# A change to a kernel

A Trainium2 kernel in raw Bass. Each change is traced through the code before it is run; then its result is given, and at the end why.

## The inputs

From the reference program:

~~~python
D_MODEL = 1024
BATCH = 1
SEQ = 512
DEPTH = 1
CHUNK = 64
CONV_W = D_MODEL
CONV_A_K = 3
LRU_W = D_MODEL
LRU_HEADS = 8
LRU_BW = LRU_W // LRU_HEADS
CONV_B_K = 4
LRU_C = 8.0
D_FF = 4 * D_MODEL
N_MOD = 6
N_IN = 3 * CONV_W + 2 * LRU_W + 2 * D_MODEL
EPS = 1e-6
SPLITS = (CONV_W, 2 * CONV_W, 3 * CONV_W, 3 * CONV_W + LRU_W,
          3 * CONV_W + 2 * LRU_W, 3 * CONV_W + 2 * LRU_W + D_MODEL)
kernel_name = "hybrid_shortconv_rglru_sandwich_adaln"
_drawn_inputs = setup_inputs
def setup_inputs(seed: int = 0) -> dict:
    key = jax.random.key(seed)
    ks = jax.random.split(key, 24)
    L, D = DEPTH, D_MODEL
    f32 = jnp.float32
    def nrm(k, shape, scale):
        return jax.random.normal(k, shape, f32) * scale
    u = jax.random.uniform(ks[15], (L, LRU_W), f32, 0.9, 0.999)
    return {
        "x": nrm(ks[0], (BATCH, SEQ, D), 1.0),
        "c": nrm(ks[1], (BATCH, D), 1.0),
        "w_mod": nrm(ks[2], (L, D, N_MOD * D), 0.5 * D ** -0.5),
        "b_mod": nrm(ks[3], (L, N_MOD * D), 0.02),
        "g_pre_mix": 1.0 + nrm(ks[4], (L, D), 0.02),
        "g_post_mix": 1.0 + nrm(ks[5], (L, D), 0.02),
        "w_in": nrm(ks[6], (L, D, N_IN), D ** -0.5),
        "conv_a_w": nrm(ks[7], (L, CONV_A_K, CONV_W), CONV_A_K ** -0.5),
        "conv_a_b": nrm(ks[8], (L, CONV_W), 0.02),
        "w_a_out": nrm(ks[9], (L, CONV_W, D), CONV_W ** -0.5),
        "conv_b_w": nrm(ks[10], (L, CONV_B_K, LRU_W), CONV_B_K ** -0.5),
        "conv_b_b": nrm(ks[11], (L, LRU_W), 0.02),
        "w_gate_r": nrm(ks[12], (L, LRU_HEADS, LRU_BW, LRU_BW), LRU_BW ** -0.5),
        "b_gate_r": nrm(ks[13], (L, LRU_W), 0.02),
        "w_gate_i": nrm(ks[14], (L, LRU_HEADS, LRU_BW, LRU_BW), LRU_BW ** -0.5),
        "b_gate_i": nrm(ks[16], (L, LRU_W), 0.02),
        "lru_lambda": jnp.log(u) - jnp.log1p(-u),
        "w_b_out": nrm(ks[17], (L, LRU_W, D), LRU_W ** -0.5),
        "w_o": nrm(ks[18], (L, D, D), D ** -0.5),
        "g_pre_mlp": 1.0 + nrm(ks[19], (L, D), 0.02),
        "g_post_mlp": 1.0 + nrm(ks[20], (L, D), 0.02),
        "w_mlp_up": nrm(ks[21], (L, D, D_FF), D ** -0.5),
        "w_mlp_down": nrm(ks[22], (L, D_FF, D), D_FF ** -0.5),
    }
def setup_inputs(seed=0):
    import zlib
    import numpy as np
    out = dict(_drawn_inputs(seed))
    spreads = {}
    factors = {'g_pre_mix': 5.911,
     'g_post_mix': 8.0,
     'conv_a_b': 64.0,
     'conv_b_b': 64.0,
     'b_gate_r': 200.0,
     'b_gate_i': 200.0,
     'g_pre_mlp': 28.139,
     'g_post_mlp': 104.964}
    for name, (base, spread) in spreads.items():
        noise = np.random.default_rng([zlib.crc32(name.encode()), seed]).standard_normal(out[name].shape)
        drawn = base * np.exp(spread * noise) if base else spread * noise
        out[name] = __import__('jax').numpy.asarray(drawn.astype(out[name].dtype))
    for name, factor in factors.items():
        out[name] = (out[name] * factor).astype(out[name].dtype)
    return out
~~~

## The kernel

This version passes the check below. Parts that the changes do not touch are left out, as marked.

~~~python
import concourse.bass as bass
from concourse import mybir
from contextlib import ExitStack
def hybrid_layer_kernel(nc, x, c, w_mod, b_mod, g_pre_mix, g_post_mix, w_in, conv_a_w, conv_a_b,
                        w_a_out, conv_b_w, conv_b_b, w_gate_r, b_gate_r, w_gate_i, b_gate_i,
                        lru_lambda, w_b_out, w_o, g_pre_mlp, g_post_mlp, w_mlp_up, w_mlp_down, out):
    f32 = mybir.dt.float32
    f32r = mybir.dt.float32r
    ALU = mybir.AluOpType
    ACT = mybir.ActivationFunctionType
    AX = mybir.AxisListType
    ds = bass.ds
    P = 128
    SEQ, D = x.shape[1], x.shape[2]
    NB = D // P
    TB = SEQ // P
    FB = w_mlp_up.shape[2] // P
    HALF = D // 2
    KA, KB = conv_a_w.shape[1], conv_b_w.shape[1]
    EPS = 1e-6
    LRU_C = 8.0
    RING = 4
    U_MIX, U_GATE, U_BOUT, U_WO, U_UP = 0, 4 * NB, 8 * NB, 9 * NB, 10 * NB
    U_DOWN = U_UP + FB
    U_END = U_DOWN + FB
# ... lines 26 to 34 left out
    COL_B, COL_C, COL_V, COL_XB, COL_G, COL_UA, COL_UB = [j * D for j in range(7)]
    ctx = ExitStack()
    with ctx:
        def sem(name):
            return ctx.enter_context(nc.semaphore(name))
        def sb(name, shape, dt=f32):
            return ctx.enter_context(nc.sbuf_tensor(name, shape, dt))
# ... lines 42 to 45 left out
        s_mlp = sb("s_mlp", [P, NB])
        mcol = sb("mcol", [P, 4 * NB])
# ... lines 48 to 55 left out
        KIB = 1024
        ROW = SEQ * 4
# ... lines 58 to 61 left out
        arena = ctx.enter_context(nc.sbuf_tensor("arena", [P, arena_bytes // 4], f32))
        O_XS, O_HT, O_YA, O_YB, O_RING, O_RAW, O_HM, O_MB, O_MR, O_GS = [
            base + KIB * k for k in (0, 16, 48, 80, 112, 144, 160, 176, 192, 200)]
        def at(name, shape, off, dt=f32):
            return nc.alloc_sbuf_tensor_at(name, shape, dt, offset=off)
# ... lines 67 to 79 left out
        h2_hi = at("h2_hi", [P, NB, SEQ], O_YB, f32r)
        h2_lo = at("h2_lo", [P, NB, SEQ], O_YB + 16 * KIB, f32r)
# ... lines 82 to 84 left out
        xnt = at("xnt", [P, NB, SEQ], O_HM)
# ... lines 86 to 110 left out
        h2f = at("h2f", [P, NB, P], O_HM + 8 * KIB)
# ... lines 112 to 118 left out
        ps = ctx.enter_context(nc.psum_tensor("ps", [P, 8, HALF], f32))
        B_R, B_I, B_T0, B_T1 = 4, 5, 6, 7
        C_GX, C_GM, C_AW, C_AB, C_BW = 0, NB, 2 * NB, (2 + KA) * NB, (3 + KA) * NB
        C_BB = C_BW + KB * NB
        C_BR, C_BI, C_LAM = C_BB + NB, C_BB + 2 * NB, C_BB + 3 * NB
        C_BS, C_BC = C_LAM + NB, C_LAM + 2 * NB
        NCOL = C_BC + NB
# ... lines 126 to 180 left out
        xnt_ready = sem("xnt_ready")
        xnt_ready_dve = sem("xnt_ready_dve")
# ... lines 183 to 187 left out
        xc_tap = sem("xc_tap")
# ... lines 189 to 191 left out
        c_copied = sem("c_copied")
        cv_ready = sem("cv_ready")
        ca_tap = sem("ca_tap")
        ca_conv = sem("ca_conv")
        ya_f32 = sem("ya_f32")
# ... lines 197 to 210 left out
        gelu_ready = sem("gelu_ready")
# ... lines 212 to 214 left out
        siga_ready = sem("siga_ready")
        m_part = sem("m_part")
        sigb_ready = sem("sigb_ready")
        mod_acc = sem("mod_acc")
        mod_sum = sem("mod_sum")
        mod_copied = sem("mod_copied")
# ... lines 221 to 236 left out
        xn2_ready = sem("xn2_ready")
        xn2_tr = sem("xn2_tr")
        h2_f32 = sem("h2_f32")
        h2_hi_ready = sem("h2_hi_ready")
        h2_lo_ready = sem("h2_lo_ready")
        relu_ready = sem("relu_ready")
        hid_ready = sem("hid_ready")
# ... lines 244 to 255 left out
        SP_STEPS = 16
        WO_ORDER = [0, 1, RING, 2, RING + 1, 3, RING + 2, RING + 3]
        def wo_count(k):
            return split_count(U_WO) + WO_ORDER.index(k)
        def split_count(u):
            return u - RING + 1
        def wait(eng, semaphore, count):
            if not isinstance(count, int) or count > 0:
                eng.wait_ge(semaphore, count)
        def mm3(dst, l_hi, l_lo, r_hi, r_lo, first, last):
            nc.tensor.matmul(dst, l_hi, r_hi, start=first, stop=False)
            nc.tensor.matmul(dst, l_hi, r_lo, start=False, stop=False)
            return nc.tensor.matmul(dst, l_lo, r_hi, start=False, stop=last)
        def load_vectors(eng, some, semaphore):
            for off, rows in some:
                eng.dma_start(vrows[off:off + rows.shape[0], :], rows).then_inc(semaphore, 16)
# ... lines 272 to 274 left out
            def load_unit(u, slot, src):
                wait(sp_eng, w_lo_ready, split_count(u - RING))
                sp_eng.sem_inc(loads_begun, 1)
                dst = raw[:, slot, :]
                if len(src.shape) == 3:
                    dst = dst.rearrange("p (k n) -> p k n", k=NB)
                sp_eng.dma_start(dst, src).then_inc(raw_in[slot], 16)
            def load_gates(n):
                wait(sp_eng, g_lo_ready, n)
                sp_eng.dma_start(graw[:, 0, :], w_gate_r[0, ds(n, 1)].rearrange("a p j -> p (a j)")).then_inc(graw_in, 16)
                sp_eng.dma_start(graw[:, 1, :], w_gate_i[0, ds(n, 1)].rearrange("a p j -> p (a j)")).then_inc(graw_in, 16)
            def load_mod0(i):
                wait(sp_eng, mod0_acc, NB // 2 * (i - M0_BUFS + 1))
                ks = slice(i % 2 * NB // 2, (i % 2 + 1) * NB // 2)
                for a in range(2):
                    col = a * D + i // 2 * 2 * P
                    sp_eng.dma_start(mod0_raw[:, i % M0_BUFS, :, a, :],
                                     w_mod_v[:, ks, col:col + 2 * P]).then_inc(mod0_in[i % M0_BUFS], 16)
            def load_first_units(half, semaphore):
                ks = slice(half * NB // 2, (half + 1) * NB // 2)
                for j, col in enumerate((COL_XB, COL_C, COL_V, COL_B)):
                    sp_eng.dma_start(raw0[:, j, :].rearrange("p (k n) -> p k n", k=NB)[:, ks, :],
                                     w_in_v[:, ks, col:col + P]).then_inc(semaphore, 16)
# ... lines 298 to 327 left out
            def mod_and_next(n, nxt, nxt_cols):
                for j, (view, col) in enumerate(nxt_cols):
                    wait(sp_eng, mod_acc, 8 * n + 2 * j - 2)
                    sp_eng.sem_inc(loads_begun, 1)
                    sp_eng.dma_start(modraw[:, j % 2, :, :],
                                     w_mod_v[:, 2 * j:2 * j + 2, ds(2 * D + n * HALF, HALF)]).then_inc(modraw_in[j % 2], 16)
                    load_unit(U_GATE + 4 * n + 4 + j, j, view[:, :, ds(col + nxt * P, P)])
# ... lines 335 to 385 left out
        def _(act):
            A = nc.scalar.activation
            def split_hi(u, slot, u_free=None):
                if u_free is None:
                    u_free = 0 if isinstance(u, int) and u < 2 * RING else u - RING + 1
                wait(act, unit_done, u_free)
                act.wait_ge(raw_in[slot], 16 * (u // RING))
                A(w_hi[:, slot, :], raw[:, slot, :], ACT.Copy).then_inc(w_hi_ready, 1)
# ... lines 394 to 398 left out
            for t in range(TB):
                act.wait_ge(xr_in[t], 16)
                wait(act, x_sq, t)
                A(junk0[:, :], xs[:, t, :], ACT.Square, accum_out=stat[:, t:t + 1]).then_inc(x_sq, 1)
                act.wait_ge(x_sq, t + 1)
# ... lines 404 to 406 left out
            def first_units_hi(q):
                cs = slice(2 * q * P, 2 * (q + 1) * P)
                A(w0_hi[:, :, cs], raw0[:, :, cs], ACT.Copy).then_inc(w0_hi_ready, 1)
            act.wait_ge(x_tr, NB)
            for k in (NB - 1, 0, 1, 2, 3):
                A(xnt[:, k, :], ps[:, k, :], ACT.Copy).then_inc(xnt_ready, 1)
                if k == NB - 1:
                    act.wait_ge(raw0a_in, 16 * RING)
                    first_units_hi(0)
            act.wait_ge(xnt_ready, 5)
            for k in range(NB):
                act.wait_ge(col0_ready, 3 * (k // 2 + 1))
                if k == 4:
                    act.wait_ge(xnt_ready_dve, 3)
                A(xnt[:, k, :], xnt[:, k, :], ACT.Identity, scale=s_mix[:, k:k + 1], bias=mcol[:, k:k + 1]).then_inc(h_f32, 1)
                act.wait_ge(h_f32, k + 1)
                A(ht_hi[:, k, :], xnt[:, k, :], ACT.Copy).then_inc(h_hi, 1)
                if k == 0:
                    split_hi(RING, 0)
# ... lines 426 to 430 left out
            def split_gates(n):
                wait(act, gates_done, n)
                act.wait_ge(graw_in, 32 * (n + 1))
                A(g_hi[:, :, :], graw[:, :, :], ACT.Copy).then_inc(g_hi_ready, 1)
            def recurrence(n):
                act.wait_ge(gates_done, n + 1)
                A(r_t[:, :], ps[:, B_R, :], ACT.Sigmoid, bias=cols[:, ds(C_BR + n, 1)]).then_inc(r_ready, 1)
                A(i_t[:, :], ps[:, B_I, :], ACT.Sigmoid, bias=cols[:, ds(C_BI + n, 1)]).then_inc(i_ready, 1)
                act.wait_ge(r_ready, n + 1)
                A(t_t[:, :], r_t[:, :], ACT.Tanh, scale=k_pos[:, ds(n, 1)]).then_inc(t_ready, 1)
                A(a_t[:, :], r_t[:, :], ACT.Exp, scale=k_neg[:, ds(n, 1)]).then_inc(a_ready, 1)
                act.wait_ge(a_ready, n + 1)
                A(q_t[:, :], a_t[:, :], ACT.Square).then_inc(q_ready, 1)
            def recurrence_root(n):
                act.wait_ge(q2_ready, n + 1)
                A(q_t[:, :], q_t[:, :], ACT.Sqrt).then_inc(mult_ready, 1)
            def mix(n, after_xb, splits, xb_bank=0):
                act.wait_ge(unit_done, 4 * n + 1)
                wait(act, xc_conv, 3 * n)
                A(xbp[:, KB - 1:], ps[:, xb_bank, :], ACT.Copy).then_inc(xb_copied, 1)
                wait(act, ix_ready, n)
                A(xc[:, :], ps[:, xb_bank, :], ACT.Identity, scale=cols[:, ds(C_BW + (KB - 1) * NB + n, 1)],
                  bias=cols[:, ds(C_BB + n, 1)]).then_inc(xc_tap, 1)
                first = isinstance(n, int) and n == 0
                if first:
                    act.wait_ge(unit_done, 2)
                    A(c_sb[:, :], ps[:, 1, :], ACT.Copy).then_inc(c_copied, 1)
                if splits[0] is not None:
                    split_hi(splits[0], splits[0] % RING if isinstance(n, int) else 0)
                after_xb()
                wait(act, gates_done, n)
                act.wait_ge(xc_conv, 3 * (n + 1))
                A(xc_hi[:, :], xc[:, :], ACT.Copy).then_inc(xc_hi_ready, 1)
                split_gates(n)
                if not first:
                    act.wait_ge(unit_done, 4 * n + 2)
                    wait(act, cv_ready, n)
                    A(c_sb[:, :], ps[:, 1, :], ACT.Copy).then_inc(c_copied, 1)
                if splits[1] is not None:
                    split_hi(splits[1], splits[1] % RING if isinstance(n, int) else 1)
                act.wait_ge(cv_ready, n + 1)
                wait(act, ya_lo_ready, n)
                A(ca[:, :], cvp[:, KA - 1:], ACT.Identity, scale=cols[:, ds(C_AW + (KA - 1) * NB + n, 1)],
                  bias=cols[:, ds(C_AB + n, 1)]).then_inc(ca_tap, 1)
                if splits[2] is not None:
                    split_hi(splits[2], splits[2] % RING if isinstance(n, int) else 2)
                act.wait_ge(ya_f32, n + 1)
                A(ya_hi[:, ds(n, 1), :], ca[:, None, :], ACT.Copy).then_inc(ya_hi_ready, 1)
                if splits[3] is not None:
                    split_hi(splits[3], splits[3] % RING if isinstance(n, int) else 3)
# ... lines 481 to 483 left out
            recurrence(0)
            mix(1, lambda: recurrence_root(0), (None,) + tuple(2 * RING + j for j in range(1, RING)), B_T0)
            with act.Fori(2, NB) as n:
                recurrence(n - 1)
                mix(n, lambda: recurrence_root(n - 1), tuple(4 * n + RING + j for j in range(RING)))
            recurrence(NB - 1)
            def mod_columns(n):
                act.wait_ge(mod_sum, n + 1)
                A(modb[:, ds(n * HALF, HALF)], ps[:, B_T0, :], ACT.Copy).then_inc(mod_copied, 1)
            def gate(n, after_u_a):
                act.wait_ge(unit_done, U_GATE + 4 * n + 1)
                wait(act, yb_lo_ready, n)
                A(gel[:, :], ps[:, 0, :], ACT.Gelu_apprx_tanh).then_inc(gelu_ready, 1)
                split_hi(U_GATE + 4 * n + 4, 0)
                act.wait_ge(unit_done, U_GATE + 4 * n + 2)
                wait(act, m_part, n)
                A(sig_a[:, :], ps[:, 1, :], ACT.Sigmoid).then_inc(siga_ready, 1)
                split_hi(U_GATE + 4 * n + 5, 1)
                act.wait_ge(yb_f32, n + 1)
                A(yb_hi[:, ds(n, 1), :], gel[:, None, :], ACT.Copy).then_inc(yb_hi_ready, 1)
                split_hi(U_GATE + 4 * n + 6, 2)
                after_u_a()
                act.wait_ge(unit_done, U_GATE + 4 * n + 4)
                A(sig_b[:, ds(n, 1), :], ps[:, 3:4, :], ACT.Sigmoid).then_inc(sigb_ready, 1)
                split_hi(U_GATE + 4 * n + 7, 3)
# ... lines 509 to 514 left out
            def w_o_hi(k):
                j = k % RING
                if k >= RING:
                    act.wait_ge(unit_done, U_BOUT + k + 1)
                act.wait_ge(raw_in[j], 16 * ((U_WO + k) // RING))
                A((wo2_hi if k < RING else w_hi)[:, j, :], raw[:, j, :], ACT.Copy).then_inc(w_hi_ready, 1)
# ... lines 521 to 530 left out
            def y_squares(t):
                if t < TB - 1:
                    act.wait_ge(y_done, t + 1)
                else:
                    act.wait_ge(unit_done, U_UP)
                for h in range(2):
                    A(junk[:, h * HALF:(h + 1) * HALF], ps[:, 2 * (t % 2) + h, :], ACT.Square,
                      accum_out=ysum[:, 2 * t + h:2 * t + h + 1]).then_inc(y_sq, 1)
                act.wait_ge(y_sq, 3 * t + 1)
                A(ysum[:, 2 * TB + t:2 * TB + t + 1], ysum[:, 2 * t:2 * t + 1], ACT.Identity, scale=1.0 / D,
                  bias=eps_t[:, 0:1]).then_inc(y_sq, 1)
                act.wait_ge(y_sq, 3 * t + 3)
                A(stat[:, 12:13], ysum[:, 2 * t + 1:2 * t + 2], ACT.Sqrt, scale=1.0 / D,
                  bias=ysum[:, 2 * TB + t:2 * TB + t + 1]).then_inc(y_sqrt, 1)
            def up_split_hi(j):
                split_hi(U_UP + j, j, U_WO + j + 1)
            for t in range(TB):
                y_squares(t)
                if t == TB - 1:
                    up_split_hi(2)
                act.wait_ge(x1_ready, t + 1)
                A(junk[:, :], xs[:, t, :], ACT.Square, accum_out=stat[:, t:t + 1]).then_inc(x1_sq, 1)
                act.wait_ge(x1_sq, t + 1)
                A(stat[:, 13:14], stat[:, t:t + 1], ACT.Sqrt, scale=1.0 / D, bias=eps_t[:, 0:1]).then_inc(x1_sqrt, 1)
                if t == TB - 2:
                    up_split_hi(0)
                    up_split_hi(1)
                if t == TB - 1:
                    up_split_hi(3)
                act.wait_ge(xn2_tr, t + 1)
                wait(act, h2_lo_ready, t)
                for k in range(NB):
                    A(h2f[:, k, :], ps[:, B_R + k // 4 + 2 * (t % 2), (k % 4) * P:(k % 4 + 1) * P], ACT.Identity,
                      scale=s_mlp[:, k:k + 1], bias=mcol[:, 2 * NB + k:2 * NB + k + 1]).then_inc(h2_f32, 1)
                act.wait_ge(h2_f32, NB * (t + 1))
                A(h2_hi[:, :, t * P:(t + 1) * P], h2f[:, :, :], ACT.Copy).then_inc(h2_hi_ready, 1)
            def up(n, j):
                act.wait_ge(unit_done, U_UP + n + 1)
                wait(act, hid_ready, n - 1)
                A(relu_t[:, j % 2, :], ps[:, j, :], ACT.Relu).then_inc(relu_ready, 1)
                split_hi(U_UP + n + RING, j)
            def hidden_hi(n, j):
                if not isinstance(n, int):
                    act.wait_ge(unit_done, U_DOWN + n - RING + 1)
                act.wait_ge(hid_ready, n + 1)
                A(hd_hi[:, ds(j, 1), :], hid[:, ds(n, 1), :], ACT.Copy).then_inc(hd_hi_ready, 1)
            for n in range(2):
                up(n, n)
# ... lines 579 to 601 left out
        def _(dve):
            V = nc.vector
            def f(t):
                return t.bitcast(f32)
            def split_lo(u, slot):
                dve.wait_ge(w_hi_ready, split_count(u))
                V.tensor_tensor(w_lo[:, slot, :], raw[:, slot, :], f(w_hi[:, slot, :]), ALU.subtract).then_inc(w_lo_ready, 1)
# ... lines 609 to 636 left out
            def mod0_steps(i, steps=range(NB // 2), softplus_from=None):
                if i >= NB:
                    return
                if steps.start == 0:
                    dve.wait_ge(mod0_in[i % M0_BUFS], 32 * (i // M0_BUFS + 1))
                acc = mod0[:, :, i // 2 * 2 * P:(i // 2 + 1) * 2 * P]
                for m in steps:
                    k = i % 2 * NB // 2 + m
                    part = mod0_raw[:, i % M0_BUFS, m, :, :]
                    if k == 0:
                        V.tensor_scalar(acc, part, c_act[:, 0:1], None, ALU.mult).then_inc(mod0_acc, 1)
                    else:
                        dve.wait_ge(mod0_acc, i // 2 * NB + k)
                        V.scalar_tensor_tensor(acc, part, c_act[:, k:k + 1], acc, ALU.mult, ALU.add).then_inc(mod0_acc, 1)
                    if softplus_from is not None and softplus_from < SP_STEPS:
                        softplus_step(softplus_from + m)
# ... lines 653 to 656 left out
            V.scalar_tensor_tensor(sp[:, 0, :], cols[:, C_LAM:C_LAM + NB], -1.0, cols[:, C_LAM:C_LAM + NB],
                                   ALU.mult, ALU.min).then_inc(sp_step, 1)
            V.tensor_scalar(cols[:, C_BC:C_BC + NB], cols[:, C_BC:C_BC + NB], 1.0, None, ALU.add).then_inc(cols_ready, 1)
            for t in range(TB):
                dve.wait_ge(x_sqrt, t + 1)
                V.reciprocal(stat[:, 8 + t:9 + t], stat[:, 4 + t:5 + t]).then_inc(x_rstd, 1)
                dve.wait_ge(x_rstd, t + 1)
                V.tensor_scalar(xs[:, t, :], xs[:, t, :], stat[:, 8 + t:9 + t], None, ALU.mult).then_inc(x_norm, 1)
            mod0_steps(1)
            dve.wait_ge(x_tr, NB)
            for k in (6, 4, 5):
                V.tensor_copy(xnt[:, k, :], ps[:, k, :]).then_inc(xnt_ready_dve, 1)
            dve.wait_ge(cols_ready, 2)
            for p in range(NB // 2):
                if p > 0:
                    mod0_steps(2 * p + 2, range(0, 2), softplus_from=8 * p)
                dve.wait_ge(mod0_sum, p + 1)
                k = 2 * p
                V.tensor_tensor(mcol[:, k:k + 2], ps[:, B_T1, k:k + 2], cols[:, C_BS + k:C_BS + k + 2], ALU.add).then_inc(col0_ready, 1)
                for k in (2 * p, 2 * p + 1):
                    V.scalar_tensor_tensor(s_mix[:, k:k + 1], ps[:, B_T1, NB + k:NB + k + 1], cols[:, C_BC + k:C_BC + k + 1],
                                           cols[:, C_GX + k:C_GX + k + 1], ALU.add, ALU.mult).then_inc(col0_ready, 1)
                mod0_steps(2 * p + 2, range(0 if p == 0 else 2, 4), softplus_from=8 * p)
                for k in (2 * p, 2 * p + 1):
                    if k % 2 == 1:
                        mod0_steps(2 * p + 3, softplus_from=8 * p + 4)
                    dve.wait_ge(h_hi, k + 1)
                    V.tensor_tensor(ht_lo[:, k, :], xnt[:, k, :], f(ht_hi[:, k, :]), ALU.subtract).then_inc(h_lo, 1)
                    if k == 0:
                        split_lo(RING, 0)
            split_lo(RING + 1, 1)
            dve.wait_ge(sp_step, SP_STEPS + 1)
            def diagonal_product(src, count):
                wait(dve, diag_step, 2 * count)
                V.tensor_tensor(picked, src.rearrange("p (b j) -> p b j", j=P),
                                ident[:, None, :].to_broadcast([P, HALF // P, P]), ALU.mult).then_inc(diag_step, 1)
            def diagonal_sum(dst, count):
                dve.wait_ge(diag_step, 2 * count + 1)
                V.tensor_reduce(dst, picked, AX.X, ALU.add).then_inc(diag_step, 1)
            def recurrence_gates(n):
                dve.wait_ge(i_ready, n + 1)
                V.tensor_tensor(i_t[:, :], i_t[:, :], xc[:, :], ALU.mult).then_inc(ix_ready, 1)
                dve.wait_ge(q_ready, n + 1)
                V.scalar_tensor_tensor(q_t[:, :], q_t[:, :], 1.0, t_t[:, :], ALU.add, ALU.mult).then_inc(q2_ready, 1)
            def recurrence_scan(n):
                dve.wait_ge(mult_ready, n + 1)
                dve.wait_ge(ix_ready, n + 1)
                V.tensor_tensor(i_t[:, :], i_t[:, :], q_t[:, :], ALU.mult).then_inc(bx_ready, 1)
                dve.wait_ge(bx_ready, n + 1)
                V.tensor_tensor_scan(hm[:, ds(n, 1), :].rearrange("p a n -> p (a n)"), a_t[:, :], i_t[:, :], 0.0, ALU.mult, ALU.add).then_inc(scan_ready, 1)
            def mix(n, after_conv, splits):
                first = isinstance(n, int) and n == 0
                if first:
                    dve.wait_ge(unit_done, 3)
                    dve.wait_ge(c_copied, 1)
                    V.tensor_tensor(cvp[:, KA - 1:], c_sb[:, :], ps[:, 2, :], ALU.mult).then_inc(cv_ready, 1)
                dve.wait_ge(xc_tap, n + 1)
                for k in range(KB - 1):
                    wait(dve, xc_conv, 3 * n + k)
                    V.scalar_tensor_tensor(xc[:, :], xbp[:, k:k + SEQ], cols[:, ds(C_BW + k * NB + n, 1)], xc[:, :],
                                           ALU.mult, ALU.add).then_inc(xc_conv, 1)
                if splits[0] is not None:
                    split_lo(splits[0], splits[0] % RING if isinstance(n, int) else 0)
                after_conv()
                dve.wait_ge(xc_hi_ready, n + 1)
                wait(dve, gates_done, n)
                V.tensor_tensor(xc_lo[:, :], xc[:, :], f(xc_hi[:, :]), ALU.subtract).then_inc(xc_lo_ready, 1)
                dve.wait_ge(g_hi_ready, n + 1)
                V.tensor_tensor(g_lo[:, :, :], graw[:, :, :], f(g_hi[:, :, :]), ALU.subtract).then_inc(g_lo_ready, 1)
                if splits[1] is not None:
                    split_lo(splits[1], splits[1] % RING if isinstance(n, int) else 1)
                if not first:
                    dve.wait_ge(unit_done, 4 * n + 3)
                    dve.wait_ge(c_copied, n + 1)
                    wait(dve, ca_tap, n)
                    V.tensor_tensor(cvp[:, KA - 1:], c_sb[:, :], ps[:, 2, :], ALU.mult).then_inc(cv_ready, 1)
                if splits[2] is not None:
                    split_lo(splits[2], splits[2] % RING if isinstance(n, int) else 2)
                dve.wait_ge(ca_tap, n + 1)
                for k in range(KA - 1):
                    wait(dve, ca_conv, 2 * n + k)
                    V.scalar_tensor_tensor(ca[:, :], cvp[:, k:k + SEQ], cols[:, ds(C_AW + k * NB + n, 1)], ca[:, :],
                                           ALU.mult, ALU.add).then_inc(ca_conv, 1)
                dve.wait_ge(unit_done, 4 * n + 4)
                dve.wait_ge(ca_conv, 2 * (n + 1))
                V.tensor_tensor(ca[:, :], ca[:, :], ps[:, 3, :], ALU.mult).then_inc(ya_f32, 1)
                dve.wait_ge(ya_hi_ready, n + 1)
                V.tensor_tensor(ya_lo[:, ds(n, 1), :], ca[:, None, :], f(ya_hi[:, ds(n, 1), :]), ALU.subtract).then_inc(ya_lo_ready, 1)
                if splits[3] is not None:
                    split_lo(splits[3], splits[3] % RING if isinstance(n, int) else 3)
            mix(0, lambda: None, (RING + 2, RING + 3, RING + 4, None))
            recurrence_gates(0)
            mix(1, lambda: recurrence_scan(0), (None,) + tuple(2 * RING + j for j in range(1, RING)))
            with dve.Fori(2, NB) as n:
                recurrence_gates(n - 1)
                mix(n, lambda: recurrence_scan(n - 1), tuple(4 * n + RING + j for j in range(RING)))
            recurrence_gates(NB - 1)
            recurrence_scan(NB - 1)
            dve.wait_ge(bmod_in, 16)
            def gate(n):
                def mod_chunk(j):
                    dve.wait_ge(modraw_in[j % 2], 16 * (2 * n + j // 2 + 1))
                    for a in range(2):
                        wait(dve, mod_acc, 8 * n + 2 * j + a)
                        V.scalar_tensor_tensor(modb[:, ds(n * HALF, HALF)], modraw[:, j % 2, a, :],
                                               c_act[:, 2 * j + a:2 * j + a + 1], modb[:, ds(n * HALF, HALF)],
                                               ALU.mult, ALU.add).then_inc(mod_acc, 1)
                mod_chunk(0)
                dve.wait_ge(gelu_ready, n + 1)
                dve.wait_ge(scan_ready, n + 1)
                V.tensor_tensor(gel[:, None, :], gel[:, None, :], hm[:, ds(n, 1), :], ALU.mult).then_inc(yb_f32, 1)
                split_lo(U_GATE + 4 * n + 4, 0)
                mod_chunk(1)
                split_lo(U_GATE + 4 * n + 5, 1)
                dve.wait_ge(yb_hi_ready, n + 1)
                V.tensor_tensor(yb_lo[:, ds(n, 1), :], gel[:, None, :], f(yb_hi[:, ds(n, 1), :]), ALU.subtract).then_inc(yb_lo_ready, 1)
                mod_chunk(2)
                dve.wait_ge(unit_done, U_GATE + 4 * n + 3)
                dve.wait_ge(siga_ready, n + 1)
                V.tensor_tensor(hm[:, ds(n, 1), :], sig_a[:, None, :], ps[:, 2:3, :], ALU.mult).then_inc(m_part, 1)
                split_lo(U_GATE + 4 * n + 6, 2)
                mod_chunk(3)
                split_lo(U_GATE + 4 * n + 7, 3)
# ... lines 780 to 782 left out
            def w_o_lo(k):
                j = k % RING
                dve.wait_ge(w_hi_ready, wo_count(k))
                hi, lo = (wo2_hi, wo2_lo) if k < RING else (w_hi, w_lo)
                V.tensor_tensor(lo[:, j, :], raw[:, j, :], f(hi[:, j, :]), ALU.subtract).then_inc(w_lo_ready, 1)
# ... lines 788 to 816 left out
            for t in range(TB):
# ... lines 818 to 824 left out
                dve.wait_ge(y_gained, 2 * t + 2)
                dve.wait_ge(xr_in[t], 32)
                V.scalar_tensor_tensor(xs[:, t, :], y1[:, :], stat[:, 14:15], xs[:, t, :], ALU.mult, ALU.add).then_inc(x1_ready, 1)
                if t == TB - 1:
                    split_lo(U_UP + 2, 2)
                dve.wait_ge(x1_sqrt, t + 1)
                V.reciprocal(stat[:, 15:16], stat[:, 13:14]).then_inc(x1_rstd, 1)
                dve.wait_ge(x1_rstd, t + 1)
                wait(dve, xn2_tr, t)
                V.tensor_scalar(xn2[:, :], xs[:, t, :], stat[:, 15:16], None, ALU.mult).then_inc(xn2_ready, 1)
                if t == TB - 2:
                    split_lo(U_UP, 0)
                    split_lo(U_UP + 1, 1)
                if t == TB - 1:
                    split_lo(U_UP + 3, 3)
                dve.wait_ge(h2_hi_ready, t + 1)
                V.tensor_tensor(h2_lo[:, :, t * P:(t + 1) * P], h2f[:, :, :], f(h2_hi[:, :, t * P:(t + 1) * P]),
                                ALU.subtract).then_inc(h2_lo_ready, 1)
            V.tensor_tensor(modb[:, 3 * D:4 * D], modb[:, 3 * D:4 * D], g_bc[:, 1, :], ALU.mult).then_inc(gm_ready, 1)
            def up(n, j):
                dve.wait_ge(relu_ready, n + 1)
                r = relu_t[:, j % 2:j % 2 + 1, :]
                V.tensor_tensor(hid[:, ds(n, 1), :], r, r, ALU.mult).then_inc(hid_ready, 1)
                split_lo(U_UP + n + RING, j)
            def hidden_lo(n, j):
                dve.wait_ge(hd_hi_ready, n + 1)
                V.tensor_tensor(hd_lo[:, ds(j, 1), :], hid[:, ds(n, 1), :], f(hd_hi[:, ds(j, 1), :]),
                                ALU.subtract).then_inc(hd_lo_ready, 1)
            for n in range(2):
                up(n, n)
# ... lines 855 to 882 left out
        def _(pe):
            def column_unit(u, slot, r_hi, r_lo, bank):
                pe.wait_ge(w_lo_ready, split_count(u))
                for k in range(NB):
                    last = mm3(ps[:, bank, :], w_hi[:, slot, k * P:(k + 1) * P], w_lo[:, slot, k * P:(k + 1) * P],
                               r_hi[:, k, :], r_lo[:, k, :], k == 0, k == NB - 1)
                last.then_inc(unit_done, 1)
# ... lines 890 to 904 left out
            def mod0_columns(p):
                pe.wait_ge(mod0_acc, NB * (p + 1))
                for j in (2 * p, 2 * p + 1):
                    for a in range(2):
                        last = nc.tensor.matmul(ps[:, B_T1, a * NB + j:a * NB + j + 1], mod0[:, a, j * P:(j + 1) * P],
                                                ones[:, 0:1], start=True, stop=True)
                last.then_inc(mod0_sum, 1)
            pe.wait_ge(xnt_ready, 1)
            pe.wait_ge(const_ready, 3)
            mod0_columns(0)
            pe.wait_ge(xnt_ready, 5)
            for k in range(NB):
                if k % 2 == 0:
                    pe.wait_ge(w0_lo_ready, k // 2 + 1)
                pe.wait_ge(h_lo, k + 1)
                ks = slice(k * P, (k + 1) * P)
                for j in range(RING + 1):
                    if k == 0 and j == RING:
                        pe.wait_ge(xnt_ready_dve, 1)
                        pe.wait_ge(w_lo_ready, split_count(RING))
                    if k % 2 == 1 and j == 0 and k + 1 < NB:
                        mod0_columns((k + 1) // 2)
                    bank, wh, wl = (j, w0_hi[:, j, ks], w0_lo[:, j, ks]) if j < RING else (B_T0, w_hi[:, 0, ks], w_lo[:, 0, ks])
                    last = mm3(ps[:, bank, :], wh, wl, ht_hi[:, k, :], ht_lo[:, k, :], k == 0, k == NB - 1)
                    if k == NB - 1:
                        last.then_inc(unit_done, 1)
            def gates(n):
                pe.wait_ge(xc_lo_ready, n + 1)
                pe.wait_ge(g_lo_ready, n + 1)
                wait(pe, r_ready, n)
                mm3(ps[:, B_R, :], g_hi[:, 0, :], g_lo[:, 0, :], xc_hi[:, :], xc_lo[:, :], True, True)
                wait(pe, i_ready, n)
                mm3(ps[:, B_I, :], g_hi[:, 1, :], g_lo[:, 1, :], xc_hi[:, :], xc_lo[:, :], True, True).then_inc(gates_done, 1)
            def mix(n, after_xb, after_c):
                if not isinstance(n, int):
                    pe.wait_ge(xc_tap, n)
                    column_unit(4 * n, 0, ht_hi, ht_lo, 0)
                    after_xb()
                pe.wait_ge(c_copied, n)
                column_unit(4 * n + 1, 1, ht_hi, ht_lo, 1)
                after_c()
                pe.wait_ge(cv_ready, n)
                column_unit(4 * n + 2, 2, ht_hi, ht_lo, 2)
                pe.wait_ge(ya_f32, n)
                column_unit(4 * n + 3, 3, ht_hi, ht_lo, 3)
            mix(1, lambda: None, lambda: gates(0))
            with pe.Fori(2, NB) as n:
                mix(n, lambda: gates(n - 1), lambda: None)
            gates(NB - 1)
            def gate(n, bank_sems, before, between):
                u = U_GATE + 4 * n
                pe.wait_ge(bank_sems[0], n + before)
                column_unit(u, 0, ht_hi, ht_lo, 0)
                pe.wait_ge(bank_sems[1], n + before)
                column_unit(u + 1, 1, ht_hi, ht_lo, 1)
                between()
                pe.wait_ge(bank_sems[2], n + before)
                pe.wait_ge(ya_lo_ready, NB)
                column_unit(u + 2, 2, ya_hi, ya_lo, 2)
                pe.wait_ge(bank_sems[3], n + before)
                column_unit(u + 3, 3, ht_hi, ht_lo, 3)
            def mod_columns(n):
                pe.wait_ge(mod_acc, 8 * (n + 1))
                if not isinstance(n, int):
                    wait(pe, mod_copied, n)
                nc.tensor.matmul(ps[:, B_T0, :], ones[:, :], modb[:, ds(n * HALF, HALF)], start=True, stop=True).then_inc(mod_sum, 1)
            gate(0, (xc_tap, c_copied, cv_ready, ya_f32), NB, lambda: None)
            with pe.Fori(1, NB) as n:
                gate(n, (gelu_ready, siga_ready, m_part, sigb_ready), 0, lambda: mod_columns(n - 1))
            pe.wait_ge(yb_lo_ready, NB)
            for bank_sem in (gelu_ready, siga_ready, m_part, sigb_ready):
                pe.wait_ge(bank_sem, NB)
            for j in range(RING):
                column_unit(U_BOUT + j, j, yb_hi, yb_lo, j)
                if j == 0:
                    mod_columns(NB - 1)
# ... lines 981 to 984 left out
            TR_AFTER = 5
            def transposes(t):
                pe.wait_ge(xn2_ready, t + 1)
                if t >= 2:
                    pe.wait_ge(h2_f32, NB * (t - 1))
                for k in range(NB):
                    last = nc.tensor.transpose(ps[:, B_R + k // 4 + 2 * (t % 2), (k % 4) * P:(k % 4 + 1) * P],
                                               xn2[:, k * P:(k + 1) * P], ident[:, :])
                last.then_inc(xn2_tr, 1)
            for t in range(TB):
                if t < 2:
# ... lines 996 to 1014 left out
            def up_first(j, tokens):
                pe.wait_ge(w_lo_ready, split_count(U_UP + j))
                for k in range(NB):
                    last = mm3(ps[:, j, tokens], w_hi[:, j, k * P:(k + 1) * P], w_lo[:, j, k * P:(k + 1) * P],
                               h2_hi[:, k, tokens], h2_lo[:, k, tokens], k == 0, k == NB - 1)
                if tokens.start > 0:
                    last.then_inc(unit_done, 1)
            first, second = slice(0, SEQ // 2), slice(SEQ // 2, SEQ)
            pe.wait_ge(h2_lo_ready, TB // 2)
            up_first(0, first)
            up_first(1, first)
            pe.wait_ge(y_gained, 2 * TB)
            up_first(2, first)
            transposes(TB - 1)
            up_first(3, first)
            pe.wait_ge(h2_lo_ready, TB)
            for j in range(RING):
                up_first(j, second)
            with pe.Fori(1, FB // RING) as q:
# ... lines 1034 to 1036 left out
            def down(slot, t, first, last, halves=range(2)):
                for h in halves:
                    cs = slice(h * HALF, (h + 1) * HALF)
                    mm = mm3(ps[:, 2 * t + h, :], hd_hi[:, slot, t * P:(t + 1) * P], hd_lo[:, slot, t * P:(t + 1) * P],
                             w_hi[:, slot, cs], w_lo[:, slot, cs], first, last)
                return mm
            def split_ready(n):
                pe.wait_ge(hd_lo_ready, n + 1)
                pe.wait_ge(w_lo_ready, split_count(U_DOWN + n))
# ... lines 1046 to 1074 left out
_INS = ['x', 'c', 'w_mod', 'b_mod', 'g_pre_mix', 'g_post_mix', 'w_in', 'conv_a_w', 'conv_a_b',
        'w_a_out', 'conv_b_w', 'conv_b_b', 'w_gate_r', 'b_gate_r', 'w_gate_i', 'b_gate_i',
        'lru_lambda', 'w_b_out', 'w_o', 'g_pre_mlp', 'g_post_mlp', 'w_mlp_up', 'w_mlp_down']
_OUTS = [((1, 512, 1024), 'float32')]
def kernel(**inputs):
# ... lines 1080 to 1085 left out
    for name in _INS:
        a = _np.ascontiguousarray(inputs[name])
        arrays[f"in_{name}_dram"] = a
        args.append(nc.dram_tensor(f"in_{name}_dram", a.shape, _mybir.dt.from_np(a.dtype), kind="ExternalInput").ap())
    for i, (shape, dtype) in enumerate(_OUTS):
        dt = _mybir.dt.from_np(_np.dtype(dtype))
        args.append(nc.dram_tensor(f"out_{i}_dram", shape, dt, kind="ExternalOutput").ap())
# ... lines 1093 to 1096 left out
~~~

## The check

Each version is built for the chip and then run in the instruction-level simulator with its race detector on. The run must end, and the outputs must be finite and agree with the reference within bounds. A version can fail by a data race, a semaphore race, a deadlock, NaN or inf, wrong values, a read of memory that it has not written, or a refusal by the build. The simulator fills memory that was never written with NaN and refuses most reads of bytes that still belong to an earlier tile. The race detector takes semaphore waits and drains, with what follows from them, as order. Queue order serves between TensorE's matmuls and transposes, except in the row-tile case below; on another engine it does not order a compute instruction's write after an earlier compute instruction's read, whatever the distance. It also counts as data races, when nothing orders them, two engines on one PSUM bank and 32-partition quadrant, reads included; two matmuls from different row tiles of one tiling mode into one bank and quadrant; and two Pool instructions in which different Q7 cores both read or both write the same 16 partitions, the cores being counted from each operand's start partition. A wait on an engine's compute instruction covers its earlier compute instructions. Most reads of SBUF or PSUM bytes last written under another tensor's name are refused, padding included.

## Change 1, to the kernel above

~~~diff
--- before.py
+++ after.py
@@ -237,6 +237,7 @@
         xn2_ready = sem("xn2_ready")
         xn2_tr = sem("xn2_tr")
         h2_f32 = sem("h2_f32")
+        h2_f32_dve = sem("h2_f32_dve")
         h2_hi_ready = sem("h2_hi_ready")
         h2_lo_ready = sem("h2_lo_ready")
         relu_ready = sem("relu_ready")
@@ -408,16 +409,16 @@
                 cs = slice(2 * q * P, 2 * (q + 1) * P)
                 A(w0_hi[:, :, cs], raw0[:, :, cs], ACT.Copy).then_inc(w0_hi_ready, 1)
             act.wait_ge(x_tr, NB)
-            for k in (NB - 1, 0, 1, 2, 3):
+            for k in (NB - 1, 0, 1, 2):
                 A(xnt[:, k, :], ps[:, k, :], ACT.Copy).then_inc(xnt_ready, 1)
-                if k == NB - 1:
+                if k == 1:
                     act.wait_ge(raw0a_in, 16 * RING)
                     first_units_hi(0)
-            act.wait_ge(xnt_ready, 5)
+            act.wait_ge(xnt_ready, 4)
             for k in range(NB):
                 act.wait_ge(col0_ready, 3 * (k // 2 + 1))
-                if k == 4:
-                    act.wait_ge(xnt_ready_dve, 3)
+                if k == 3:
+                    act.wait_ge(xnt_ready_dve, 4)
                 A(xnt[:, k, :], xnt[:, k, :], ACT.Identity, scale=s_mix[:, k:k + 1], bias=mcol[:, k:k + 1]).then_inc(h_f32, 1)
                 act.wait_ge(h_f32, k + 1)
                 A(ht_hi[:, k, :], xnt[:, k, :], ACT.Copy).then_inc(h_hi, 1)
@@ -484,8 +485,9 @@
             recurrence(0)
             mix(1, lambda: recurrence_root(0), (None,) + tuple(2 * RING + j for j in range(1, RING)), B_T0)
             with act.Fori(2, NB) as n:
+                split_hi(4 * n + RING, 0)
                 recurrence(n - 1)
-                mix(n, lambda: recurrence_root(n - 1), tuple(4 * n + RING + j for j in range(RING)))
+                mix(n, lambda: recurrence_root(n - 1), (None,) + tuple(4 * n + RING + j for j in range(1, RING)))
             recurrence(NB - 1)
             def mod_columns(n):
                 act.wait_ge(mod_sum, n + 1)
@@ -546,24 +548,26 @@
                 split_hi(U_UP + j, j, U_WO + j + 1)
             for t in range(TB):
                 y_squares(t)
+                if t == TB - 2:
+                    up_split_hi(0)
                 if t == TB - 1:
-                    up_split_hi(2)
+                    up_split_hi(3)
                 act.wait_ge(x1_ready, t + 1)
                 A(junk[:, :], xs[:, t, :], ACT.Square, accum_out=stat[:, t:t + 1]).then_inc(x1_sq, 1)
                 act.wait_ge(x1_sq, t + 1)
                 A(stat[:, 13:14], stat[:, t:t + 1], ACT.Sqrt, scale=1.0 / D, bias=eps_t[:, 0:1]).then_inc(x1_sqrt, 1)
                 if t == TB - 2:
-                    up_split_hi(0)
                     up_split_hi(1)
-                if t == TB - 1:
-                    up_split_hi(3)
+                    up_split_hi(2)
                 act.wait_ge(xn2_tr, t + 1)
-                wait(act, h2_lo_ready, t)
-                for k in range(NB):
-                    A(h2f[:, k, :], ps[:, B_R + k // 4 + 2 * (t % 2), (k % 4) * P:(k % 4 + 1) * P], ACT.Identity,
+                wait(act, h2_lo_ready, 2 * t)
+                for k in range(NB // 2):
+                    A(h2f[:, k, :], ps[:, B_R + 2 * (t % 2), k * P:(k + 1) * P], ACT.Identity,
                       scale=s_mlp[:, k:k + 1], bias=mcol[:, 2 * NB + k:2 * NB + k + 1]).then_inc(h2_f32, 1)
-                act.wait_ge(h2_f32, NB * (t + 1))
-                A(h2_hi[:, :, t * P:(t + 1) * P], h2f[:, :, :], ACT.Copy).then_inc(h2_hi_ready, 1)
+                for part, semaphore in enumerate((h2_f32, h2_f32_dve)):
+                    act.wait_ge(semaphore, NB // 2 * (t + 1))
+                    ks = slice(part * NB // 2, (part + 1) * NB // 2)
+                    A(h2_hi[:, ks, t * P:(t + 1) * P], h2f[:, ks, :], ACT.Copy).then_inc(h2_hi_ready, 1)
             def up(n, j):
                 act.wait_ge(unit_done, U_UP + n + 1)
                 wait(act, hid_ready, n - 1)
@@ -664,8 +668,10 @@
                 V.tensor_scalar(xs[:, t, :], xs[:, t, :], stat[:, 8 + t:9 + t], None, ALU.mult).then_inc(x_norm, 1)
             mod0_steps(1)
             dve.wait_ge(x_tr, NB)
-            for k in (6, 4, 5):
-                V.tensor_copy(xnt[:, k, :], ps[:, k, :]).then_inc(xnt_ready_dve, 1)
+            def evacuate(banks):
+                for k in banks:
+                    V.tensor_copy(xnt[:, k, :], ps[:, k, :]).then_inc(xnt_ready_dve, 1)
+            evacuate((3, 6))
             dve.wait_ge(cols_ready, 2)
             for p in range(NB // 2):
                 if p > 0:
@@ -676,8 +682,13 @@
                 for k in (2 * p, 2 * p + 1):
                     V.scalar_tensor_tensor(s_mix[:, k:k + 1], ps[:, B_T1, NB + k:NB + k + 1], cols[:, C_BC + k:C_BC + k + 1],
                                            cols[:, C_GX + k:C_GX + k + 1], ALU.add, ALU.mult).then_inc(col0_ready, 1)
-                mod0_steps(2 * p + 2, range(0 if p == 0 else 2, 4), softplus_from=8 * p)
+                if p == 0:
+                    evacuate((4, 5))
+                else:
+                    mod0_steps(2 * p + 2, range(2, 4), softplus_from=8 * p)
                 for k in (2 * p, 2 * p + 1):
+                    if k == 1:
+                        mod0_steps(2, softplus_from=0)
                     if k % 2 == 1:
                         mod0_steps(2 * p + 3, softplus_from=8 * p + 4)
                     dve.wait_ge(h_hi, k + 1)
@@ -748,8 +759,9 @@
             recurrence_gates(0)
             mix(1, lambda: recurrence_scan(0), (None,) + tuple(2 * RING + j for j in range(1, RING)))
             with dve.Fori(2, NB) as n:
+                split_lo(4 * n + RING, 0)
                 recurrence_gates(n - 1)
-                mix(n, lambda: recurrence_scan(n - 1), tuple(4 * n + RING + j for j in range(RING)))
+                mix(n, lambda: recurrence_scan(n - 1), (None,) + tuple(4 * n + RING + j for j in range(1, RING)))
             recurrence_gates(NB - 1)
             recurrence_scan(NB - 1)
             dve.wait_ge(bmod_in, 16)
@@ -825,21 +837,28 @@
                 dve.wait_ge(y_gained, 2 * t + 2)
                 dve.wait_ge(xr_in[t], 32)
                 V.scalar_tensor_tensor(xs[:, t, :], y1[:, :], stat[:, 14:15], xs[:, t, :], ALU.mult, ALU.add).then_inc(x1_ready, 1)
+                if t == TB - 2:
+                    split_lo(U_UP, 0)
                 if t == TB - 1:
-                    split_lo(U_UP + 2, 2)
+                    split_lo(U_UP + 3, 3)
                 dve.wait_ge(x1_sqrt, t + 1)
                 V.reciprocal(stat[:, 15:16], stat[:, 13:14]).then_inc(x1_rstd, 1)
                 dve.wait_ge(x1_rstd, t + 1)
                 wait(dve, xn2_tr, t)
                 V.tensor_scalar(xn2[:, :], xs[:, t, :], stat[:, 15:16], None, ALU.mult).then_inc(xn2_ready, 1)
                 if t == TB - 2:
-                    split_lo(U_UP, 0)
                     split_lo(U_UP + 1, 1)
-                if t == TB - 1:
-                    split_lo(U_UP + 3, 3)
-                dve.wait_ge(h2_hi_ready, t + 1)
-                V.tensor_tensor(h2_lo[:, :, t * P:(t + 1) * P], h2f[:, :, :], f(h2_hi[:, :, t * P:(t + 1) * P]),
-                                ALU.subtract).then_inc(h2_lo_ready, 1)
+                    split_lo(U_UP + 2, 2)
+                dve.wait_ge(xn2_tr, t + 1)
+                wait(dve, h2_lo_ready, 2 * t)
+                for k in range(NB // 2, NB):
+                    V.tensor_scalar(h2f[:, k, :], ps[:, B_I + 2 * (t % 2), (k - NB // 2) * P:(k - NB // 2 + 1) * P],
+                                    s_mlp[:, k:k + 1], mcol[:, 2 * NB + k:2 * NB + k + 1], ALU.mult, ALU.add).then_inc(h2_f32_dve, 1)
+                for part in range(2):
+                    dve.wait_ge(h2_hi_ready, 2 * t + part + 1)
+                    ks = slice(part * NB // 2, (part + 1) * NB // 2)
+                    V.tensor_tensor(h2_lo[:, ks, t * P:(t + 1) * P], h2f[:, ks, :], f(h2_hi[:, ks, t * P:(t + 1) * P]),
+                                    ALU.subtract).then_inc(h2_lo_ready, 1)
             V.tensor_tensor(modb[:, 3 * D:4 * D], modb[:, 3 * D:4 * D], g_bc[:, 1, :], ALU.mult).then_inc(gm_ready, 1)
             def up(n, j):
                 dve.wait_ge(relu_ready, n + 1)
@@ -912,7 +931,8 @@
             pe.wait_ge(xnt_ready, 1)
             pe.wait_ge(const_ready, 3)
             mod0_columns(0)
-            pe.wait_ge(xnt_ready, 5)
+            pe.wait_ge(xnt_ready, 4)
+            pe.wait_ge(xnt_ready_dve, 1)
             for k in range(NB):
                 if k % 2 == 0:
                     pe.wait_ge(w0_lo_ready, k // 2 + 1)
@@ -920,7 +940,7 @@
                 ks = slice(k * P, (k + 1) * P)
                 for j in range(RING + 1):
                     if k == 0 and j == RING:
-                        pe.wait_ge(xnt_ready_dve, 1)
+                        pe.wait_ge(xnt_ready_dve, 2)
                         pe.wait_ge(w_lo_ready, split_count(RING))
                     if k % 2 == 1 and j == 0 and k + 1 < NB:
                         mod0_columns((k + 1) // 2)
@@ -950,14 +970,14 @@
             mix(1, lambda: None, lambda: gates(0))
             with pe.Fori(2, NB) as n:
                 mix(n, lambda: gates(n - 1), lambda: None)
-            gates(NB - 1)
-            def gate(n, bank_sems, before, between):
+            def gate(n, bank_sems, before, after_g, after_u_a):
                 u = U_GATE + 4 * n
                 pe.wait_ge(bank_sems[0], n + before)
                 column_unit(u, 0, ht_hi, ht_lo, 0)
+                after_g()
                 pe.wait_ge(bank_sems[1], n + before)
                 column_unit(u + 1, 1, ht_hi, ht_lo, 1)
-                between()
+                after_u_a()
                 pe.wait_ge(bank_sems[2], n + before)
                 pe.wait_ge(ya_lo_ready, NB)
                 column_unit(u + 2, 2, ya_hi, ya_lo, 2)
@@ -968,13 +988,12 @@
                 if not isinstance(n, int):
                     wait(pe, mod_copied, n)
                 nc.tensor.matmul(ps[:, B_T0, :], ones[:, :], modb[:, ds(n * HALF, HALF)], start=True, stop=True).then_inc(mod_sum, 1)
-            gate(0, (xc_tap, c_copied, cv_ready, ya_f32), NB, lambda: None)
+            gate(0, (xc_tap, c_copied, cv_ready, ya_f32), NB, lambda: gates(NB - 1), lambda: None)
             with pe.Fori(1, NB) as n:
-                gate(n, (gelu_ready, siga_ready, m_part, sigb_ready), 0, lambda: mod_columns(n - 1))
+                gate(n, (gelu_ready, siga_ready, m_part, sigb_ready), 0, lambda: None, lambda: mod_columns(n - 1))
             pe.wait_ge(yb_lo_ready, NB)
-            for bank_sem in (gelu_ready, siga_ready, m_part, sigb_ready):
+            for j, bank_sem in enumerate((gelu_ready, siga_ready, m_part, sigb_ready)):
                 pe.wait_ge(bank_sem, NB)
-            for j in range(RING):
                 column_unit(U_BOUT + j, j, yb_hi, yb_lo, j)
                 if j == 0:
                     mod_columns(NB - 1)
@@ -986,7 +1005,8 @@
             def transposes(t):
                 pe.wait_ge(xn2_ready, t + 1)
                 if t >= 2:
-                    pe.wait_ge(h2_f32, NB * (t - 1))
+                    pe.wait_ge(h2_f32, NB // 2 * (t - 1))
+                    pe.wait_ge(h2_f32_dve, NB // 2 * (t - 1))
                 for k in range(NB):
                     last = nc.tensor.transpose(ps[:, B_R + k // 4 + 2 * (t % 2), (k % 4) * P:(k % 4 + 1) * P],
                                                xn2[:, k * P:(k + 1) * P], ident[:, :])
@@ -1015,19 +1035,19 @@
             def up_first(j, tokens):
                 pe.wait_ge(w_lo_ready, split_count(U_UP + j))
                 for k in range(NB):
+                    if k % (NB // 2) == 0:
+                        pe.wait_ge(h2_lo_ready, 2 * (tokens.stop // P) - 1 + k // (NB // 2))
                     last = mm3(ps[:, j, tokens], w_hi[:, j, k * P:(k + 1) * P], w_lo[:, j, k * P:(k + 1) * P],
                                h2_hi[:, k, tokens], h2_lo[:, k, tokens], k == 0, k == NB - 1)
                 if tokens.start > 0:
                     last.then_inc(unit_done, 1)
             first, second = slice(0, SEQ // 2), slice(SEQ // 2, SEQ)
-            pe.wait_ge(h2_lo_ready, TB // 2)
             up_first(0, first)
             up_first(1, first)
             pe.wait_ge(y_gained, 2 * TB)
             up_first(2, first)
             transposes(TB - 1)
             up_first(3, first)
-            pe.wait_ge(h2_lo_ready, TB)
             for j in range(RING):
                 up_first(j, second)
             with pe.Fori(1, FB // RING) as q:
~~~

### Trace

1. The hunks in order.
   - New semaphore `h2_f32_dve`.
   - ACT start: bank 3's evacuation moves to DVE; `first_units_hi(0)` now follows k == 1; `xnt_ready` totals 4; the DVE wait is at k == 3 for 4.
   - ACT recurrence loop: `split_hi(4n+RING, 0)` hoisted to the top of the body.
   - ACT y part: up units split in the order 0, 1, 2, 3; h2f halves 0..3 on ACT, 4..7 on DVE; `h2_hi` written in two halves.
   - DVE start: `evacuate((3, 6))`, later `evacuate((4, 5))`; `mod0_steps(2)` moved to k == 1.
   - DVE loop: `split_lo` hoisted.
   - PE: waits on `xnt_ready` 4 and `xnt_ready_dve` 1 and 2; `gates(NB-1)` moved into `gate(0)`; per-bank waits before B_OUT; transposes wait on both h2f semaphores; `up_first` waits inside its k loop.

2. PSUM banks at the start. ACT evacuates 7, 0, 1, 2; DVE evacuates 3, 6, then 4, 5. PE writes `mod0_columns(0)` to bank 7 (B_T1) after `xnt_ready >= 1`, which is bank 7's copy, the first ACT increment. Matmul units j = 0..3 write banks 0..3 after `xnt_ready >= 4` (7, 0, 1, 2) and `xnt_ready_dve >= 1` (bank 3). Unit j == RING writes B_T0 = 6 after `xnt_ready_dve >= 2`, which is bank 6. Banks 4 and 5 are read by DVE later; their next PE writer is `gates(0)`, after `xc_lo_ready >= 1`, a DVE increment issued after the copies. A wait on an engine's compute instruction covers its earlier compute instructions, so that closes.

3. Does DVE read bank 7 (`ps[:, B_T1, ...]`) while PE writes it? `mod0_sum >= p+1` precedes each read; the next `mod0_columns(p+1)` waits `mod0_acc >= NB*(p+2)`. For p = 0: count 16 needs chunks 2 and 3. Chunk 2 now runs at k == 1 and chunk 3 right after it, both past the p = 0 reads. For p = 1: chunks 4 and 5, with chunk 4's first two steps before the p = 1 reads, but its last two and chunk 5 after them. The count of 24 is reached after those reads.

4. Does the move of `mod0_steps(2)` deadlock or break `mod0_acc` arithmetic? Step counts use `i//2*NB + k`: chunk 2 begins with k == 0 and no wait; its later steps wait 9, 10, 11; chunk 3 waits 12 to 15. The order stays 0, 1, 2, 3. For k == 0 of the p = 0 loop DVE waits `h_hi >= 1`, then does `ht_lo`, then `split_lo(RING, 0)`, which needs `w_hi_ready` of unit 4. ACT issues `split_hi(RING, 0)` right after `h_hi` 1 with no dependence on chunk 2. SP's `load_mod0` waits `mod0_acc`, only later in time. The softplus indices: old `softplus_from=0` with range(0,4) gave steps 0..3 and chunk 3 gave 4..7; the new call passes the default `range(NB // 2)`, also 0..3. The body of `softplus_step` is left out, but its order is unchanged.

5. ACT loop over k. ACT reads `xnt[:,3]` in place after `xnt_ready_dve >= 4`, which covers 3, 6, 4, 5. Columns 0..2 and 7 are ACT's own and covered by `xnt_ready >= 4`. At k == 3, `col0_ready >= 6` is awaited first, then `xnt_ready_dve >= 4`; `evacuate((4, 5))` is issued after the p = 0 `col0_ready` increments and before DVE's wait on `h_hi >= 1`. ACT reaches `h_hi` 1 with `col0_ready >= 3` alone. No cycle. For `col0_ready` 6, DVE needs `mod0_sum` 2, from PE's `mod0_columns(1)` at k = 1, j = 0, after `h_lo >= 2`. `h_lo` 2 needs `h_hi` 2, from ACT at k = 1 with `col0_ready >= 3`. PE at k = 0, j == RING needs `xnt_ready_dve >= 2`, and unit RING's split; both come early. `mod0_acc >= 16` comes from chunks 2 and 3, issued by DVE before its wait for `h_hi >= 2`.

   ACT's `first_units_hi(0)` is now after k == 1, then bank 2. Would DVE wait for `w0_hi_ready` before something ACT needs? The new place on ACT precedes every later ACT wait except `raw0a_in`, which SP supplies, so no DVE dependence is introduced.

6. Hoisted split in the loops, unit 4n+4, slot 0, n = 2..7. ACT: `wait(act, unit_done, u - 3) = 4n+1`, then `raw_in[0] >= 16*(u // RING)`, that is 16(n+1). `unit_done >= 4n+1` means PE has finished `column_unit(4n)`, with the slot free. PE in mix(n) waits `xc_tap >= n`, then runs `column_unit(4n)` before `gates(n-1)`.
   - `xc_tap >= n` is signalled by ACT mix(n-1), which is before the hoist. For n = 2: unit 8 needs `w_lo_ready >= 5`, unit 8's low split. Unit 8 is split where? mix(0) takes splits up to RING+4 = 8 on DVE, as `splits[2]`. At mix(1) splits 9..11. So unit 8 is split before n = 2.
   - PE then must also have finished mix(1): `ya_f32 >= 1`, `cv_ready >= 1`, `gates(0)`; all prior to the loop.
   - In a middle trip n = 5: unit 20 was split at n = 4's hoist. PE reaches `column_unit(20)` after trip 4's units 17, 18, 19, which need `c_copied >= 4`, `cv_ready >= 4`, `ya_f32 >= 4` and the low splits 17..19 from trip n = 3. Also `gates(3)` in trip 4: it waits `xc_lo_ready >= 4` (mix 3) and `r_ready >= 3`. Nothing waits on ACT trip 5 work.

7. Does ACT's wait stall `recurrence(n-1)` that PE needs? `recurrence(n-1)` waits `gates_done >= n`, that is `gates(n-1)`, which PE runs in trip n right after `column_unit(4n)`. So `unit_done 4n+1` precedes `gates_done n` in PE order already, and the hoist waits for something earlier.

   SP's `raw_in[0]` for unit 4n+4: `load_unit` waits `w_lo_ready >= split_count(u - RING) = 4n-3`; the low split of unit 4n must be done, which was at DVE's trip n-1 hoist. Its order against `load_gates` is in omitted lines. `load_gates(n)` waits `g_lo_ready >= n`. If SP loads gates n before unit 4n+4, it needs `g_lo_ready n`, from DVE mix(n-1): earlier. If `load_gates(n+1)` stood before unit 4n+4, it would need `g_lo_ready n+1` from mix(n), after the hoist. The SP loop is unseen; in the old order the split of 4n+4 came before `after_xb` and before `split_gates(n)` in the same trip, so ACT then already reached `raw_in` with `g_hi_ready` for n not issued. Hence the SP order must already meet this.

8. What else lay between the old and new split place? Old ACT: recurrence(n-1), then in mix `unit_done 4n+1`, `xc_conv 3n`, `xbp` copy, `ix_ready n`, `xc` tap, then split. On DVE the old split followed recurrence_gates(n-1) and three conv taps. `split_lo` waits `w_hi_ready >= split_count(4n+4) = 4n+1`. ACT order of high splits: 4n+4 first, then 4n+5.. as before, so counts agree. DVE: `w_lo_ready` order is also unchanged. Previous trip's `splits[3]` = 4(n-1)+7 = 4n+3 precedes. Slot 0's `w_lo` overwrite: DVE waits `w_hi_ready`, which follows `unit_done 4n+1`, so PE's reads of slot 0 are ordered.

   SP rewriting `raw` slot 0 for a later unit waits `w_lo_ready`, covering both readers: DVE's subtract waits ACT's copy.

9. After the loop: `mod_columns` and `gate(n)` splits follow with U_GATE+4 = 36. Slots 0..3 for units 32..35 are from trip n = 7: 4·7+4 = 32. Consistent. PE's moved `gates(7)` runs after `column_unit(32)` in gate(0). It waits `xc_lo_ready >= 8`, `g_lo_ready >= 8`, `r_ready >= 7`, `i_ready >= 7`: all from trip 7 or earlier. Before it, `bank_sems[0] = xc_tap >= 0 + 8`, ACT's mix(7), and unit 32's split. ACT after the loop runs `recurrence(7)`, waiting `gates_done 8`; PE must first pass `column_unit(32)`, needing `w_lo_ready >= 29`. That is DVE's hoist in trip 7, earlier than everything. Is bank 0 read finished? ACT's reads of bank 0 in mix(7) are the copy and the tap; `xc_tap` 8 covers both. One trailing user is ACT `split_gates(n)` waiting `gates_done >= n`, satisfied within trips: in trip 7 it needs 7, from `gates(6)` in PE's mix(7).

   ACT `gate(0)` first waits `unit_done 33`, satisfied. DVE `recurrence_gates(7)` waits `i_ready 8`, after gates(7). PE's unit 33 then waits `c_copied >= 8`, from mix(7). No cycle.

10. B_OUT waits. Bank j is now waited individually: bank 0 by `gelu_ready 8`, bank 1 by `siga_ready 8`, bank 2 by `m_part 8`, bank 3 by `sigb_ready 8`. Each covers the sole reader of that bank in `gate`. `mod_columns(NB-1)` between j = 0 and j = 1 waits `mod_acc >= 64`. `mod_acc` reaches 64 at mod_chunk(3) of DVE's gate(7), after `m_part` and after `split_lo(U_GATE+4*7+6)`, whose high split on ACT waits `unit_done` 66-3 = 63, that is unit 62 done, and `yb_f32`. Unit 66 has u - 3 = 63. PE finished all of gate(7), 64 units, before B_OUT.

   Bank 6 write at `mod_columns(7)`: `mod_copied` is only waited for a loop n (`wait` skipped when n is an int). Previously the same call stood with the same flag, with the loop over four waits ahead of it: `gelu_ready`, `siga_ready`, `m_part`, `sigb_ready` all >= 8. Now, of those four, only `gelu_ready 8` precedes it, beside `yb_lo_ready 8` and `mod_acc 64`. The question is whether ACT's copy of ps[B_T0] in `mod_columns(6)` is ordered before PE's matmul into bank 6.

11. Following that. PE gate(7) calls `mod_columns(6)` after unit 61. ACT's gate(n, after_u_a) runs `after_u_a()` between `split_hi(U_GATE+4n+6)` and the wait on `unit_done U_GATE+4n+4`, and then `sigb_ready` follows. So ACT's `mod_copied` 7 precedes `sigb_ready 8` but follows `siga_ready 8` and `yb_hi_ready 8`. The old wait `sigb_ready >= 8` covered the copy. In the new code before `mod_columns(7)`: `yb_lo_ready 8` covers ACT up to `yb_hi_ready 8`, before `split_hi(+6)` and the copy. `gelu_ready 8` is earlier still. `column_unit(U_BOUT, 0)` waits `w_lo_ready >= split_count(64+0)`, unit U_BOUT = 8·NB = 64 = U_GATE + 4·7 + 4: ACT's first split in gate(7), before the copy. `mod_acc 64` comes from mod_chunk(3), issued on DVE after `split_lo(U_GATE+4n+6, 2)`, which waits `w_hi_ready` for unit 66, ACT's split just before `after_u_a()`. So that is covered up to `split_hi(+6)`, and the copy is the next ACT instruction, uncovered by it.

12. Other order on that copy? DVE's mod_chunk(3) writes `modb[:, ds(7*HALF, HALF)]`; the copy writes `modb[:, ds(6*HALF, HALF)]`, distinct. `mod_chunk(3)` waits `modraw_in[1] >= 16*(2n+2)`; SP issues that load after `mod_acc >= 8n+2j-2` = 60 and after `load_unit(U_GATE+4n+4+2, 2)`, whose wait is `w_lo_ready >= split_count(62)`, unit 62's low split. So no path from `mod_copied` 7 to PE's write. In the loop the `wait(pe, mod_copied, n)` does it; for the int call nothing does. The `after_u_a` for the ACT gate calls sits in omitted lines 509 to 514, but the old code's omission of `mod_copied` for an int rests on the dropped `sigb_ready` wait, and the name and place match PE's `mod_columns(n-1)` after u_a.

13. Actual overlap is unlikely in time (unit 64's 24 matmuls stand between), yet the detector asks for order. ACT's copy is issued once `mod_sum 7` is there, and PE passes bank 6 again with no wait on it. It is a read of bank 6 against a later write of bank 6.

14. The h2 section, briefly. ACT reads banks 4 and 6, DVE 5 and 7 by t parity: distinct. `transposes(t)` with t >= 2 waits 4(t-1) on each. h2f reuse: ACT and DVE both wait `h2_lo_ready >= 2t`. `h2_hi` halves wait `h2_f32` and `h2_f32_dve` at 4(t+1). `up_first` with tokens.stop 256 waits 3 then 4, with 512 waits 7 then 8. `s_mlp` and `mcol` are read by DVE through scalar operands; their writers are in omitted lines, and the first read comes after `xn2_tr`. Up-split order on ACT 0, 1, 2, 3 matches DVE's 0, 1, 2, 3 and slots; `up_split_hi(2)` waits `unit_done U_WO+3`.

15. Forecast: the removal of the `sigb_ready` wait ahead of `mod_columns(NB-1)` leaves ACT's copy of bank 6 for chunk 6 unordered with PE's rewrite of bank 6. The Trainium skill's PSUM page says that bank sharing must be guarded by semaphore, per bank and quadrant. Everything else closes, so a data race on PSUM bank 6 is the expected first failure, subject to the unseen call site of ACT's `mod_columns`.

Verdict before the run: it fails with a data race (chance of passing: 14 in 100).

### Result

The version failed with a data race.

~~~text
PsumBankConflict: PSUM bank conflict (core 0): PE WRITE(ps) and the earlier Activation READ(ps) both use PSUM bank 6, partitions 0-31, and nothing orders them: the earlier instruction is Activation instruction #243 and engine PE is only synchronized with Activation instructions through #242.
Prior Instruction I-927 : ACT Activation out=[dt.float32@modb_69_set:R[Activation_tmp_925][[4096, 128], [1, 512]]] in=[dt.float32@ps_set+3072:[[4096, 128], [1, 512]], 0, 1, 0] func=ActivationFunctionType.Copy  update:S[mod_copied]++1
Current Instruction I-2931 :  PE Matmult wait:S[mod_acc]>=64 out=[dt.float32@ps_set+3072:[[4096, 128], [1, 512]]] in=[dt.float32@modb_69_set+3584:[[4096, 128], [1, 512]], dt.float32@ones_set:[[128, 128], [1, 128]]] start_tensor_calc=True stop_tensor_calc=True tile_size=(128, 128) tile_position=(0, 0)  update:S[mod_sum]++1
~~~

## Trying a fix

Steps 11 and 12 found it: Activation #243 is the `mod_copied` copy out of bank 6, PE is ordered only through #242, and `mod_acc` >= 64 cannot cover that copy. The integer call `mod_columns(NB - 1)` needs its own `mod_copied` wait, which keeps the per-bank waits of `B_OUT`.

~~~diff
--- before.py
+++ after.py
@@ -986,6 +986,5 @@
             def mod_columns(n):
                 pe.wait_ge(mod_acc, 8 * (n + 1))
-                if not isinstance(n, int):
-                    wait(pe, mod_copied, n)
+                wait(pe, mod_copied, n)
                 nc.tensor.matmul(ps[:, B_T0, :], ones[:, :], modb[:, ds(n * HALF, HALF)], start=True, stop=True).then_inc(mod_sum, 1)
             gate(0, (xc_tap, c_copied, cv_ready, ya_f32), NB, lambda: gates(NB - 1), lambda: None)
~~~

The last call now waits for `mod_copied` >= 7, which is the copy of chunk 6, and the looped calls keep their waits. That copy needs `mod_sum` 7, which PE supplies inside gate(7), and so no cycle is seen. The count rests on the left-out ACT call sites, which likely make one copy per chunk in order. The earlier fault may have hidden another in the tail, where splits and `h2f` halves moved; that is the larger risk. Chance of passing: 85 in 100.

The patched version passed the check.

The run confirms the wait for `mod_copied` >= 7, which the matmul into bank 6 lacked, and shows no second fault behind it; the patched version was not run on a chip. The patch cures the fault and gives up no part of the change: units 65 to 67 keep their per-bank waits. The forecast guessed at the left-out ACT call sites of `mod_columns`; the pass agrees with one copy per chunk. The printed lines show no other place to mend.

## Why change 1 failed

The rule, from the check's text and the Trainium skill's PSUM page, is that accesses by two engines to one bank and quadrant must be ordered, here by a semaphore wait. Before the change the loop over `bank_sem` supplied it: `sigb_ready` >= 8 stands behind ACT's `after_u_a()` and so covered the copy.

By that page an actual overlap raises an error and corrupts reads. PE runs units 63 and 64, 48 matmuls, before the write, so overlap is improbable but unguarded (not run on a chip).

The trace in hindsight. The forecast was right. Steps 10 to 12 decided it: the int call, the lost `sigb_ready` wait, and coverage ending just before the copy. The message bears out that count and the reading of the unseen ACT call site.

Step 10 stands: the split for unit 66 waits `unit_done` 66 - 4 + 1 = 63, and mod_chunk(3) of DVE's gate(7) does come after `m_part`.

Step 7 puts the low split of unit 4n in DVE's trip n-1 hoist. That is false for n = 2: unit 8 is split in mix(0), as step 6 says. The split is earlier still, so the verdict does not change.

Step 13 is incomplete: ACT's copy also follows the split for unit 66, which waits for unit 62, and unit 63's 24 matmuls stand between as well as unit 64's.

Steps 4, 5, 7, 11, 12 and 14 rested in part on left-out lines. The patched version passed, so the run found no fault in the parts that they judged sound.

To carry over. When a block of waits is split up or moved past a call, list every access that each wait covered through its engine's earlier instructions, especially where a helper skips its own wait for an int argument.
